# Post-norm tail reworked per row tile: bank order of the last matmuls, split mean squares, separate ready semaphores, per-tile output stores

A Trainium2 kernel in raw Bass, reviewed for correctness before it was run.

## The reference

~~~python
import math
import jax, jax.numpy as jnp
from jax import lax
import numpy as np
D_MODEL = 2048
BATCH = 1
SEQ = 256
DEPTH = 1
ATT_HEADS = 16
ATT_KV_HEADS = 4
ATT_HEAD_DIM = 64
ATT_GROUP = ATT_HEADS // ATT_KV_HEADS
WINDOW = 128
ATT_BLOCK = 128
M_HEADS = 4
M_QK_DIM = 128
M_V_DIM = 256
M_CHUNK = 64
CONV_WIDTH = 4
D_FF = 5632
EPS = 1e-6
ATT_Q = ATT_HEADS * ATT_HEAD_DIM
ATT_KV = ATT_KV_HEADS * ATT_HEAD_DIM
M_QK = M_HEADS * M_QK_DIM
M_V = M_HEADS * M_V_DIM
IN_SIZES = (ATT_Q, ATT_KV, ATT_KV, M_QK, M_QK, M_V, M_V, M_HEADS, M_HEADS, D_MODEL, D_MODEL)
D_IN = ATT_Q + 2 * ATT_KV + 2 * M_QK + 2 * M_V + 2 * M_HEADS + 2 * D_MODEL
kernel_name = "hybrid_swa_mlstm_macaron_block"
def rmsnorm(x, g):
    xf = x.astype(jnp.float32)
    y = xf * lax.rsqrt(jnp.mean(xf * xf, axis=-1, keepdims=True) + EPS)
    return (y * g.astype(jnp.float32)).astype(x.dtype)
def swiglu(x, wg, wu, wd):
    return (jax.nn.silu(x @ wg) * (x @ wu)) @ wd
def alibi_slopes(n):
    return jnp.exp2(-8.0 * jnp.arange(1, n + 1, dtype=jnp.float32) / n)
def split_columns(z):
    parts = []
    off = 0
    for size in IN_SIZES:
        parts.append(z[..., off:off + size])
        off += size
    return parts
def causal_depthwise_conv(x, w, b):
    S = x.shape[1]
    xp = jnp.pad(x, ((0, 0), (CONV_WIDTH - 1, 0), (0, 0)))
    y = xp[:, 0:S] * w[0]
    for j in range(1, CONV_WIDTH):
        y = y + xp[:, j:j + S] * w[j]
    return y + b
def sliding_window_attention(q, k, v, sinks):
    B, S = q.shape[0], q.shape[1]
    nb = S // ATT_BLOCK
    qb = q.reshape(B, nb, ATT_BLOCK, ATT_KV_HEADS, ATT_GROUP, ATT_HEAD_DIM)
    kb = k.reshape(B, nb, ATT_BLOCK, ATT_KV_HEADS, ATT_HEAD_DIM)
    vb = v.reshape(B, nb, ATT_BLOCK, ATT_KV_HEADS, ATT_HEAD_DIM)
    zpad = jnp.zeros_like(kb[:, :1])
    kk = jnp.concatenate([jnp.concatenate([zpad, kb[:, :-1]], axis=1), kb], axis=2)
    vv = jnp.concatenate([jnp.concatenate([zpad, vb[:, :-1]], axis=1), vb], axis=2)
    scale = 1.0 / math.sqrt(ATT_HEAD_DIM)
    s = jnp.einsum('bnqhgd,bnkhd->bnhgqk', qb, kk).astype(jnp.float32) * scale
    qi = jnp.arange(ATT_BLOCK)[:, None]
    kj = jnp.arange(2 * ATT_BLOCK)[None, :]
    dist = qi - kj + ATT_BLOCK
    blk = jnp.arange(nb)[:, None, None]
    valid = (dist >= 0) & (dist < WINDOW) & (blk * ATT_BLOCK + kj - ATT_BLOCK >= 0)
    slopes = alibi_slopes(ATT_HEADS).reshape(ATT_KV_HEADS, ATT_GROUP)
    s = s - slopes[None, None, :, :, None, None] * dist.astype(jnp.float32)[None, None, None, None]
    s = jnp.where(valid[None, :, None, None], s, -jnp.inf)
    sink = sinks.astype(jnp.float32).reshape(ATT_KV_HEADS, ATT_GROUP)[None, None, :, :, None, None]
    m = jnp.maximum(jnp.max(s, axis=-1, keepdims=True), sink)
    p = jnp.exp(s - m)
    p = p / (jnp.sum(p, axis=-1, keepdims=True) + jnp.exp(sink - m))
    o = jnp.einsum('bnhgqk,bnkhd->bnqhgd', p.astype(vv.dtype), vv)
    return o.reshape(B, S, ATT_Q)
def mlstm_chunkwise(q, k, v, i_pre, f_pre):
    B, S = q.shape[0], q.shape[1]
    nc = S // M_CHUNK
    L = M_CHUNK
    f32 = jnp.float32
    def chunks(t, d):
        return t.astype(f32).reshape(B, nc, L, M_HEADS, d).transpose(0, 3, 1, 2, 4)
    qc = chunks(q, M_QK_DIM)
    kc = chunks(k, M_QK_DIM) * (1.0 / math.sqrt(M_QK_DIM))
    vc = chunks(v, M_V_DIM)
    logi = i_pre.astype(f32).reshape(B, nc, L, M_HEADS).transpose(0, 3, 1, 2)
    logf = jax.nn.log_sigmoid(f_pre.astype(f32)).reshape(B, nc, L, M_HEADS).transpose(0, 3, 1, 2)
    b = jnp.cumsum(logf, axis=-1)
    b_last = b[..., -1]
    g = b_last[..., None] - b + logi
    def step(carry, xs):
        C, n, m = carry
        bl, gs, ks, vs = xs
        m_new = jnp.maximum(bl + m, jnp.max(gs, axis=-1))
        decay = jnp.exp(bl + m - m_new)
        w = jnp.exp(gs - m_new[..., None])
        C_new = decay[..., None, None] * C + jnp.einsum('bhl,bhlk,bhlv->bhkv', w, ks, vs)
        n_new = decay[..., None] * n + jnp.einsum('bhl,bhlk->bhk', w, ks)
        return (C_new, n_new, m_new), (C, n, m)
    init = (jnp.zeros((B, M_HEADS, M_QK_DIM, M_V_DIM), f32),
            jnp.zeros((B, M_HEADS, M_QK_DIM), f32),
            jnp.zeros((B, M_HEADS), f32))
    xs = (jnp.moveaxis(b_last, 2, 0), jnp.moveaxis(g, 2, 0), jnp.moveaxis(kc, 2, 0), jnp.moveaxis(vc, 2, 0))
    _, (C_in, n_in, m_in) = lax.scan(step, init, xs)
    C_in = jnp.moveaxis(C_in, 0, 2)
    n_in = jnp.moveaxis(n_in, 0, 2)
    m_in = jnp.moveaxis(m_in, 0, 2)
    a = b + m_in[..., None]
    D = b[..., :, None] - b[..., None, :] + logi[..., None, :]
    causal = jnp.tril(jnp.ones((L, L), dtype=bool))
    D = jnp.where(causal, D, -jnp.inf)
    m_t = jnp.maximum(a, jnp.max(D, axis=-1))
    inter_w = jnp.exp(a - m_t)
    P = jnp.einsum('bhcld,bhcsd->bhcls', qc, kc) * jnp.exp(D - m_t[..., None])
    num = jnp.einsum('bhcls,bhcsv->bhclv', P, vc) + inter_w[..., None] * jnp.einsum('bhcld,bhcdv->bhclv', qc, C_in)
    den = jnp.sum(P, axis=-1) + inter_w * jnp.einsum('bhcld,bhcd->bhcl', qc, n_in)
    h = num / jnp.maximum(jnp.abs(den), jnp.exp(-m_t))[..., None]
    return h.transpose(0, 2, 3, 1, 4).reshape(B, S, M_HEADS, M_V_DIM).astype(q.dtype)
def hybrid_mixer(u, w_in, conv_w, conv_b, attn_sinks, m_igate_b, m_fgate_b, m_head_g, w_attn_up, w_mlstm_up, w_out):
    B, S = u.shape[0], u.shape[1]
    aq, ak, av, mq, mk, mv, mo, mi, mf, ga, gm = split_columns(u @ w_in)
    att = sliding_window_attention(aq.reshape(B, S, ATT_HEADS, ATT_HEAD_DIM),
                                   ak.reshape(B, S, ATT_KV_HEADS, ATT_HEAD_DIM),
                                   av.reshape(B, S, ATT_KV_HEADS, ATT_HEAD_DIM), attn_sinks)
    qk = jax.nn.silu(causal_depthwise_conv(jnp.concatenate([mq, mk], axis=-1), conv_w, conv_b))
    h = mlstm_chunkwise(qk[..., :M_QK].reshape(B, S, M_HEADS, M_QK_DIM),
                        qk[..., M_QK:].reshape(B, S, M_HEADS, M_QK_DIM),
                        mv.reshape(B, S, M_HEADS, M_V_DIM), mi + m_igate_b, mf + m_fgate_b)
    h = rmsnorm(h, m_head_g.reshape(M_HEADS, M_V_DIM)).reshape(B, S, M_V)
    h = jax.nn.sigmoid(mo) * h
    y = jax.nn.sigmoid(ga) * (att @ w_attn_up) + jax.nn.sigmoid(gm) * (h @ w_mlstm_up)
    return y @ w_out
def setup_inputs(seed: int = 0) -> dict:
    key = jax.random.key(seed)
    ks = jax.random.split(key, 24)
    Ld = DEPTH
    def nrm(k, shape, scale):
        return jax.random.normal(k, shape, jnp.float32) * scale
    def gain(k, n):
        return 1.0 + 0.02 * jax.random.normal(k, (Ld, n), jnp.float32)
    dsc = D_MODEL ** -0.5
    fsc = D_FF ** -0.5
    return {
        "x": nrm(ks[0], (BATCH, SEQ, D_MODEL), 1.0),
        "ffn1_pre_g": gain(ks[1], D_MODEL),
        "ffn1_wg": nrm(ks[2], (Ld, D_MODEL, D_FF), dsc),
        "ffn1_wu": nrm(ks[3], (Ld, D_MODEL, D_FF), dsc),
        "ffn1_wd": nrm(ks[4], (Ld, D_FF, D_MODEL), fsc),
        "ffn1_post_g": gain(ks[5], D_MODEL),
        "mix_pre_g": gain(ks[6], D_MODEL),
        "w_in": nrm(ks[7], (Ld, D_MODEL, D_IN), dsc),
        "conv_w": nrm(ks[8], (Ld, CONV_WIDTH, 2 * M_QK), CONV_WIDTH ** -0.5),
        "conv_b": nrm(ks[9], (Ld, 2 * M_QK), 0.02),
        "attn_sinks": nrm(ks[10], (Ld, ATT_HEADS), 0.5),
        "m_igate_b": nrm(ks[11], (Ld, M_HEADS), 0.1),
        "m_fgate_b": jnp.linspace(3.0, 6.0, M_HEADS, dtype=jnp.float32)[None, :] + nrm(ks[12], (Ld, M_HEADS), 0.1),
        "m_head_g": gain(ks[13], M_V),
        "w_attn_up": nrm(ks[14], (Ld, ATT_Q, D_MODEL), ATT_Q ** -0.5),
        "w_mlstm_up": nrm(ks[15], (Ld, M_V, D_MODEL), M_V ** -0.5),
        "w_out": nrm(ks[16], (Ld, D_MODEL, D_MODEL), dsc),
        "mix_post_g": gain(ks[17], D_MODEL),
        "ffn2_pre_g": gain(ks[18], D_MODEL),
        "ffn2_wg": nrm(ks[19], (Ld, D_MODEL, D_FF), dsc),
        "ffn2_wu": nrm(ks[20], (Ld, D_MODEL, D_FF), dsc),
        "ffn2_wd": nrm(ks[21], (Ld, D_FF, D_MODEL), fsc),
        "ffn2_post_g": gain(ks[22], D_MODEL),
    }
def reference(x, ffn1_pre_g, ffn1_wg, ffn1_wu, ffn1_wd, ffn1_post_g, mix_pre_g, w_in, conv_w, conv_b,
              attn_sinks, m_igate_b, m_fgate_b, m_head_g, w_attn_up, w_mlstm_up, w_out, mix_post_g,
              ffn2_pre_g, ffn2_wg, ffn2_wu, ffn2_wd, ffn2_post_g):
    h = x
    for l in range(DEPTH):
        f = swiglu(rmsnorm(h, ffn1_pre_g[l]), ffn1_wg[l], ffn1_wu[l], ffn1_wd[l])
        h = h + 0.5 * rmsnorm(f, ffn1_post_g[l])
        y = hybrid_mixer(rmsnorm(h, mix_pre_g[l]), w_in[l], conv_w[l], conv_b[l], attn_sinks[l],
                         m_igate_b[l], m_fgate_b[l], m_head_g[l], w_attn_up[l], w_mlstm_up[l], w_out[l])
        h = h + rmsnorm(y, mix_post_g[l])
        f = swiglu(rmsnorm(h, ffn2_pre_g[l]), ffn2_wg[l], ffn2_wu[l], ffn2_wd[l])
        h = h + 0.5 * rmsnorm(f, ffn2_post_g[l])
    return h
_drawn_inputs = setup_inputs
def setup_inputs(seed=0):
    import zlib
    import numpy as np
    out = dict(_drawn_inputs(seed))
    spreads = {}
    factors = {'ffn1_pre_g': 2.901,
     'ffn1_post_g': 4.286,
     'conv_b': 5.032,
     'm_igate_b': 64.0,
     'm_head_g': 12.284,
     'mix_post_g': 11.02,
     'ffn2_pre_g': 19.41,
     'ffn2_post_g': 34.702,
     'attn_sinks': 5.657}
    for name, (base, spread) in spreads.items():
        noise = np.random.default_rng([zlib.crc32(name.encode()), seed]).standard_normal(out[name].shape)
        drawn = base * np.exp(spread * noise) if base else spread * noise
        out[name] = __import__('jax').numpy.asarray(drawn.astype(out[name].dtype))
    for name, factor in factors.items():
        out[name] = (out[name] * factor).astype(out[name].dtype)
    return out
~~~

## The kernel before

This version passed the check below.

Parts that the change does not touch are left out, as marked.

~~~python
from contextlib import ExitStack
import numpy as np
import concourse.bass as bass
from concourse import mybir
F32 = mybir.dt.float32
F32R = mybir.dt.float32r
ALU = mybir.AluOpType
ACT = mybir.ActivationFunctionType
AX = mybir.AxisListType
P = 128
EPS = 1e-6
MASKED = -1e30
def hybrid_layer(nc: bass.Bass, x, ffn1_pre_g, ffn1_wg, ffn1_wu, ffn1_wd, ffn1_post_g, mix_pre_g,
                 w_in, conv_w, conv_b, attn_sinks, m_igate_b, m_fgate_b, m_head_g, w_attn_up,
                 w_mlstm_up, w_out, mix_post_g, ffn2_pre_g, ffn2_wg, ffn2_wu, ffn2_wd, ffn2_post_g,
                 out):
    _, SEQ, D = x.shape
    F = ffn1_wg.shape[2]
    NT = SEQ // P
    ND = D // P
    NF = F // P
    COLS = 512
    NCB = D // COLS
    HEADS = attn_sinks.shape[1]
    KVH = 4
    GROUP = HEADS // KVH
    HD = 64
    MH = m_igate_b.shape[1]
    CONV = conv_w.shape[1]
    MQK = conv_w.shape[2] // 2
    QKD = MQK // MH
    MV = m_head_g.shape[1]
    VD = MV // MH
    ATT_Q, ATT_KV = HEADS * HD, KVH * HD
    assert NT == 2 and ND == 16 and NCB == 4 and QKD == P and VD == 2 * P and ATT_Q == MV == 1024
    HALF = 1024
    RAW = 4
    SPL = 4
    KC = 4
    BLOCK_CHUNKS = ND // KC
    NFB = F // COLS
    UP_CHUNKS = NFB * 2 * BLOCK_CHUNKS
    UPK = ATT_Q // P
    UP_BLOCK_CHUNKS = UPK // KC
    OFF_K = ATT_Q
    OFF_MQ = ATT_Q + 2 * ATT_KV
    OFF_MK = OFF_MQ + MQK
    OFF_MV = OFF_MK + MQK
    OFF_MO = OFF_MV + MV
    OFF_GATES = OFF_MO + MV
    OFF_GA = OFF_GATES + 2 * MH
    OFF_GM = OFF_GA + D
    IN_BLOCKS = ([("k", 0, OFF_K)] + [("q", j, j * COLS) for j in range(2)]
# ... lines 54 to 58 left out
    NIN = len(IN_BLOCKS)
    A_SLOT = NIN * 8
    M_SLOT = A_SLOT + NCB * 2 * UP_BLOCK_CHUNKS
    END_SLOT = M_SLOT + NCB * 2 * UP_BLOCK_CHUNKS
    C_UP = [0, 0]
    C_DOWN = [C_UP[0] + UP_CHUNKS, 0]
    C_MIX = C_DOWN[0] + NF
    C_OUT = C_MIX + END_SLOT // 2
    C_UP[1] = C_OUT + ND
    C_DOWN[1] = C_UP[1] + UP_CHUNKS
    H_MIX = 2 * C_MIX
    CBO = (3, 2, 0, 1)
    assert NCB == BLOCK_CHUNKS == 4
    PIECES = 2 + NCB - 1
    POOL_PIECES = NCB - 1
    def k_tile(q):
        return KC * CBO[q // 2] + 2 * (q % 2)
    QUAD = [(q, half) for q in range(RAW) for half in range(2)]
    EDGE_QUAD = [(q, half) for half in range(2) for q in range(RAW)]
    Y_END = [2 * (C_DOWN[0] + NF), 2 * (C_OUT + ND), 2 * (C_DOWN[1] + NF)]
    assert all(c % RAW == 0 for c in C_UP + C_DOWN + [C_MIX, C_OUT])
    T_DOWN = [0, NF + ND]
    T_OUT = NF
    def ends(b):
        return 8 * b + 7 if b < NIN else A_SLOT + 4 * (b - NIN) + 3
    def evac_slot(b):
        return ends(b) + 3
    EVAC_AT = {evac_slot(b): b for b in range(NIN + 2 * NCB)}
# ... lines 87 to 91 left out
    TURN_B = {8 * b + 9: b for b in (0, 1, 2, 3, 4)}
    TURN_COPY = {8 * b + 13: b for b in (0, 1, 2, 3, 4)}
    CONV_AT = {38 + 8 * q + c: (q, c) for q in range(2) for c in range(4)}
    SILU_AT = {43 + 8 * q: q for q in range(2)}
    G0 = 22
    NG = 2 * KVH
    SPLIT_SLOT = A_SLOT - SPL
    Y_BANK = (0, 2, 0, 6)
# ... lines 100 to 103 left out
    with ctx:
        def sb(name, shape, dt=F32, where=ctx):
            return where.enter_context(nc.sbuf_tensor(name, shape, dt))
        def sem(name):
            return ctx.enter_context(nc.semaphore(name))
# ... lines 109 to 147 left out
        G_PRE = [0, ND, 2 * ND]
        G_TAP = 3 * ND
        G_BIAS = G_TAP + CONV * 2 * MQK // P
        NROWS = G_BIAS + 2 * MQK // P
# ... lines 152 to 170 left out
        WTN = 3 * P
# ... lines 172 to 174 left out
        CP = SEQ + CONV - 1
# ... lines 176 to 182 left out
        ps = ctx.enter_context(nc.psum_tensor("ps", [P, 8, COLS], F32))
# ... lines 184 to 202 left out
        xs_lo_ready = sem("xs_lo_ready")
        y_bank = sem("y_bank")
        z_ready = sem("z_ready")
        z_scaled = sem("z_scaled")
        h_squared = sem("h_squared")
        h_ms = sem("h_ms")
        h_rstd = sem("h_rstd")
        y_squared = sem("y_squared")
        y_ms = sem("y_ms")
        y_rstd = sem("y_rstd")
        h_ready = sem("h_ready")
        h_ready_pool = sem("h_ready_pool")
        silu_ready = sem("silu_ready")
        prod_ready = sem("prod_ready")
        prod_turned = sem("prod_turned")
        hid_a = sem("hid_a")
        hid_v = sem("hid_v")
        act_step = sem("act_step")
        dve_step = sem("dve_step")
        wg_hi_ready = sem("wg_hi_ready")
# ... lines 223 to 273 left out
        WG = [ffn1_wg[0], ffn2_wg[0]]
        WU = [ffn1_wu[0], ffn2_wu[0]]
        WD = [ffn1_wd[0], ffn2_wd[0]]
# ... lines 277 to 280 left out
        def _(sp):
            def load_x(cb):
                c = slice(cb * COLS, (cb + 1) * COLS)
                sp.dma_start(h[:, :, c], x[0].rearrange("(t p) d -> p t d", p=P)[:, :, c]).then_inc(x_in[cb], 16)
            def load(c, slot, src, shape, first=False, after_rows=False):
                if after_rows:
                    sp.wait_ge(lo_ready, 2 * (c - slot) - RAW + 1 + slot)
                elif not first:
                    sp.wait_ge(lo_ready, 2 * c - 2 * RAW + 2)
                dst = raw[:, slot, :]
                if shape:
                    dst = dst.rearrange("p (k n) -> p k n", k=KC)
                if isinstance(c, int) and c == 0:
                    sp.dma_start(dst[:, 0:KC // 2, :], src[:, 0:KC // 2, :]).then_inc(first_half_in, 16)
                    dst, src = dst[:, KC // 2:, :], src[:, KC // 2:, :]
                sp.dma_start(dst, src).then_inc(raw_full[slot], 16)
            def by_columns(w, k0, col):
                return w.rearrange("(k p) n -> p k n", p=P)[:, k0:k0 + KC, bass.ds(col, COLS)]
# ... lines 299 to 306 left out
            def by_rows(w, base, n):
                for c in range(2 * RAW):
                    load(base + c, c % RAW, w[c * P:(c + 1) * P, :], False, after_rows=c >= RAW)
                with sp.Fori(2, n // RAW) as i:
                    for q in range(RAW):
                        load(base + i * RAW + q, q, w[bass.ds(i * (RAW * P) + q * P, P), :], False)
            sp.dma_start(rows[0:ND, :], ffn1_pre_g[0].rearrange("(k p) -> k p", p=P)).then_inc(gain_rows_in, 16)
            for e in range(2):
                up_block(e, 0, 0, first=True)
                with sp.Fori(0, NFB - 1) as i:
                    up_block(e, i + 1, i * COLS + COLS)
                by_rows(WD[e], C_DOWN[e], NF)
                if e == 0:
                    c = C_MIX
                    for _, _, col in IN_BLOCKS:
                        for q in range(BLOCK_CHUNKS):
                            load(c, c % RAW, by_columns(w_in[0], KC * CBO[q], col), True, after_rows=c < C_MIX + RAW)
                            c += 1
                    for w in (w_attn_up[0], w_mlstm_up[0]):
                        with sp.Fori(0, NCB // 2) as i:
                            for b in range(2):
                                for q in range(UP_BLOCK_CHUNKS):
                                    j = b * UP_BLOCK_CHUNKS + q
                                    load(c + i * 2 * UP_BLOCK_CHUNKS + j, j % RAW,
                                         by_columns(w, KC * q, i * (2 * COLS) + b * COLS), True)
                        c += NCB * UP_BLOCK_CHUNKS
                    by_rows(w_out[0], C_OUT, ND)
            for i, cb in enumerate(CBO):
                sp.wait_ge(h_ready, 2 * PIECES + i + 2)
                if i:
                    sp.wait_ge(h_ready_pool, 2 * POOL_PIECES + i)
                sp.dma_start(out[0].rearrange("(t p) d -> p t d", p=P)[:, :, cb * COLS:(cb + 1) * COLS],
                             h[:, :, cb * COLS:(cb + 1) * COLS]).then_inc(stored, 16)
            sp.wait_ge(stored, 16 * NCB)
        @block.gpsimd
        def _(pool):
            steps = [0]
            def step(ins):
                steps[0] += 1
                ins.then_inc(const_step, 1)
                pool.wait_ge(const_step, steps[0])
            step(pool.memset(ident[:, :], 0.0))
            step(pool.affine_select(out=ident[:, :], in_=ident[:, :], compare_op=ALU.not_equal, fill=1.0, base=0,
# ... lines 350 to 352 left out
            pool.wait_ge(hi_ready, 4)
            pool.dma_start(gain[:, :], ffn1_post_g.to_broadcast([P, D])).then_inc(gain_in, 16)
            with nc.allow_non_contiguous_dma(reason="a few gate columns and biases"):
                pool.dma_start(wg_raw[:, :, :], w_in[0].rearrange("(k p) n -> p k n", p=P)[:, :, OFF_GATES:OFF_GA]).then_inc(wg_in, 16)
# ... lines 357 to 367 left out
            step(pool.affine_select(out=future[:, :], in_=future[:, :], compare_op=ALU.is_ge, fill=MASKED, base=0,
                                    pattern=[[1, P]], channel_multiplier=-1))
            step(pool.memset(sel[:, :, :], 0.0))
            pool.affine_select(out=sel[:, :, :], in_=sel[:, :, :], compare_op=ALU.not_equal, fill=-1.0, base=0,
                               pattern=[[-1, MH], [0, P]], channel_multiplier=1).then_inc(const_ready, 1)
            def inverse_root(ms, dst, wait, count, done):
                pool.wait_ge(wait, count)
                pool.tensor_tensor(dst, ms, neg_half[:, 0:ms.shape[1]], ALU.pow).then_inc(done, 1)
            def post(p):
                inverse_root(ms_y, rs_y, y_ms, p + 1, y_rstd)
                pool.wait_ge(y_rstd, p + 1)
                pool.wait_ge(z_ready, (p + 1) * NCB * NT)
                for i, cb in enumerate(CBO[1:]):
                    c = slice(cb * COLS, (cb + 1) * COLS)
                    z_1 = z[:, 2 * cb + 1, :]
                    if p == 2:
                        pool.wait_ge(z_scaled, i + 1)
                    else:
                        step(pool.tensor_tensor(z_1, z_1, rs_y[:, 1:2].to_broadcast([P, COLS]), ALU.mult))
                    pool.tensor_tensor(h[:, 1, c], z_1, h[:, 1, c], ALU.add).then_inc(h_ready_pool, 1)
            pool.wait_ge(const_ready, 3)
            inverse_root(ms_h, rs_h, h_ms, 1, h_rstd)
            post(0)
            pool.wait_ge(h_ready, PIECES)
            pool.wait_ge(h_ready_pool, POOL_PIECES)
            pool.memset(mval[:, :, :, VD:VD + 1], 1.0).then_inc(ones_v, 1)
            pool.memset(conv_in[:, :, 0:CONV - 1], 0.0).then_inc(ones_v, 1)
            inverse_root(ms_h, rs_h, h_ms, 2, h_rstd)
            for b in range(NT):
                inverse_root(ms_m[:, b, :], rs_m[:, b, :], m_ms, b + 1, m_rstd)
            pool.wait_ge(att_split_lo, 4)
            pool.dma_start(gain[:, :], mix_post_g.to_broadcast([P, D])).then_inc(gain_in, 16)
            post(1)
            inverse_root(ms_h, rs_h, h_ms, 3, h_rstd)
            pool.wait_ge(z_ready, 2 * NCB * NT)
            pool.dma_start(gain[:, :], ffn2_post_g.to_broadcast([P, D])).then_inc(gain_in, 16)
            post(2)
        @block.scalar
        def _(act):
            steps = [0]
            def step(ins):
                steps[0] += 1
                ins.then_inc(act_step, 1)
                act.wait_ge(act_step, steps[0])
            def split_hi(H, half, slot, hw, raw_wait, first=False):
                if isinstance(H, int) and H < 2:
                    act.wait_ge((first_half_in, raw_full[0])[H], 16)
                elif half == 0:
                    act.wait_ge(raw_full[slot], raw_wait)
                if not first:
                    act.wait_ge(w_used, H - SPL + 1)
                act.activation(w_hi[:, hw, :], raw[:, slot, half * HALF:(half + 1) * HALF], ACT.Copy).then_inc(hi_ready, 1)
            def split_static(H, first=False):
                c = H // 2
                split_hi(H, H % 2, c % RAW, H % SPL, 16 * (c // RAW + 1), first)
            def turn_in(e, u):
                act.wait_ge(h_turned, e * ND // 2 + u + 1)
                for kk in range(2):
                    k = k_tile(u) + kk
                    ins = act.activation(x_hi[:, k, :], ps[:, 6 + u % 2, kk * SEQ:(kk + 1) * SEQ], ACT.Identity,
                                         scale=cols[:, G_PRE[e] + k:G_PRE[e] + k + 1])
                ins.then_inc(x_hi_ready, 1)
            def square_h(e, t):
                if e == 0 and t == 0:
                    for cb in range(NCB):
                        act.wait_ge(x_in[cb], 16)
                if e and t == 0:
                    act.wait_ge(h_ready, e * PIECES)
                    act.wait_ge(h_ready_pool, e * POOL_PIECES)
                act.activation(dropped[:, t * D:(t + 1) * D], h[:, t, :], ACT.Square,
                               accum_out=sq_h[:, t:t + 1]).then_inc(h_squared, 1)
            def squares_of_y(p, before_last=None):
                for bank in range(NCB * NT):
                    if bank == 0:
                        act.wait_ge(w_used, Y_END[p] - RAW)
                    elif bank == NCB * NT - 1:
                        if before_last:
                            before_last()
                        act.wait_ge(w_used, Y_END[p])
                    elif bank in (4, 6):
                        act.wait_ge(y_bank, 2 * p + bank // 2 - 1)
                    act.activation(dropped[:, bank * COLS:(bank + 1) * COLS], ps[:, bank, :], ACT.Square,
                                   accum_out=sq_y[:, bank % NT, bank // NT:bank // NT + 1]).then_inc(y_squared, 1)
            def begin(e, H0, split):
                if e:
                    squares_of_y(e - 1, lambda: split(0))
                else:
                    turn_in(e, 0)
                    split(0)
                    turn_in(e, 1)
                split(1)
                for u in range(ND // 2):
                    if e or u >= 2:
                        turn_in(e, u)
                    split(u + 2)
                    if u >= ND // 2 - NT:
                        square_h(e, u - (ND // 2 - NT))
# ... lines 465 to 475 left out
            def up_block(e, i, even, first, very_first=False):
                base = 4 if even else 0
                def split(j):
                    H = 2 * C_UP[e] + i * 4 * BLOCK_CHUNKS + j
# ... lines 480 to 494 left out
            def x_split(T, n, slot, phase):
                act.activation(x_hi[:, slot, :], src_tile(phase, n), ACT.Copy).then_inc(xs_hi_ready, 1)
            def rows_quad(base_c, T0, i, phase, e=None, beside=(), edge=False):
                for j, (q, half) in enumerate(EDGE_QUAD if edge else QUAD):
                    split_hi(2 * base_c + i * 2 * RAW + j, half, q, j % SPL, (i + base_c // RAW + 1) * 16)
# ... lines 500 to 531 left out
            def evacuate(b):
# ... lines 533 to 537 left out
                if kind == "k":
# ... lines 539 to 542 left out
                    act.activation(att_v[:, 0, :], ps[:, bank, ATT_KV:2 * ATT_KV], ACT.Identity,
                                   scale=rs_h[:, 0:1]).then_inc(ev_a, 1)
                elif kind in ("q", "mqk"):
                    act.wait_ge(stage_turned, b)
                    if kind == "q":
                        act.wait_ge(q_scale, 1)
                    act.activation(stage[:, 0, :], ps[:, bank, :], ACT.Identity,
                                   scale=(rs_q if kind == "q" else rs_h)[:, 0:1]).then_inc(ev_a, 1)
                elif kind == "mv":
                    act.activation(mval[:, 0, 2 * j:2 * j + 2, 0:VD], ps[:, bank, :].rearrange("p (h d) -> p h d", h=2),
                                   ACT.Identity, scale=rs_h[:, 0:1]).then_inc(ev_a, 1)
                else:
                    for t in range(NT):
# ... lines 556 to 567 left out
            def turned_tile(b, a):
# ... lines 569 to 572 left out
                return conv_in[:, 4 * (b - 3) + 2 * a:4 * (b - 3) + 2 * a + 2, CONV - 1:CP]
            def split(s):
                split_static(H_MIX + s)
            begin(1, H_MIX, split)
            act.wait_ge(h_rstd, 2)
            for s in range(END_SLOT):
# ... lines 579 to 586 left out
                if s == 27:
                    act.wait_ge(r_turned, 1)
                    act.activation(e_col, ps[:, 3, 0:16].rearrange("p (t k h) -> p t k h", t=NT, k=2)[:, :, 1, :],
                                   ACT.Exp, scale=-1.0).then_inc(e_cols, 1)
                if s in EVAC_AT:
                    evacuate(EVAC_AT[s])
# ... lines 593 to 605 left out
                if g is not None:
                    K = P * (g % 2 + 1)
# ... lines 608 to 647 left out
                if SPLIT_SLOT <= s < SPLIT_SLOT + 8:
                    q = s - SPLIT_SLOT
                    if q == 4:
                        act.wait_ge(mt_a, 1)
                        act.wait_ge(mt_v, 1)
                    src = att if q < 4 else m_T
                    k = k_tile(q)
                    act.activation(x_hi[:, k:k + 2, :], src[:, 2 * (q % 4):2 * (q % 4) + 2, :],
                                   ACT.Copy).then_inc(att_split, 1)
                for j in range(NCB - 2):
                    if s == evac_slot(NIN + NCB + j) + 3:
                        copy_y(j)
            rows_quad(C_OUT, T_OUT, 0, "out", beside={0: lambda: copy_y(NCB - 2), 5: lambda: copy_y(NCB - 1)}, edge=True)
            with act.Fori(1, ND // RAW - 1) as i:
                rows_quad(C_OUT, T_OUT, i, "out")
            rows_quad(C_OUT, T_OUT, ND // RAW - 1, "out", edge=True)
            swiglu(1)
            squares_of_y(2)
            act.wait_ge(y_rstd, 3)
            act.wait_ge(z_ready, 3 * NCB * NT)
            for cb in CBO[1:]:
                act.activation(z[:, 2 * cb + 1, :], z[:, 2 * cb + 1, :], ACT.Identity,
                               scale=rs_y[:, 1:2]).then_inc(z_scaled, 1)
        @block.vector
        def _(dve):
            steps = [0]
            def step(ins):
                steps[0] += 1
                ins.then_inc(dve_step, 1)
                dve.wait_ge(dve_step, steps[0])
            def split_lo(H, half, slot, hw):
                dve.wait_ge(hi_ready, H + 1)
                dve.tensor_tensor(w_lo[:, hw, :], raw[:, slot, half * HALF:(half + 1) * HALF],
                                  w_hi[:, hw, :].bitcast(F32), ALU.subtract).then_inc(lo_ready, 1)
            def turn_in_pair(e, u):
                dve.wait_ge(x_hi_ready, e * ND // 2 + u + 1)
                for kk in range(2):
                    k = k_tile(u) + kk
                    ins = dve.scalar_tensor_tensor(out=x_lo[:, k, :], in0=ps[:, 6 + u % 2, kk * SEQ:(kk + 1) * SEQ],
                                                   scalar=cols[:, G_PRE[e] + k:G_PRE[e] + k + 1],
                                                   in1=x_hi[:, k, :].bitcast(F32), op0=ALU.mult, op1=ALU.subtract)
                ins.then_inc(x_lo_ready, 1)
            def mean_square_h(e):
                dve.wait_ge(h_squared, 2 * e + 2)
                dve.tensor_scalar(ms_h, sq_h, 1.0 / D, EPS, ALU.mult, ALU.add).then_inc(h_ms, 1)
            def gain_y(p, bank):
                dve.wait_ge(y_squared, p * NCB * NT + bank + 1)
                c = bank // NT * COLS
                dve.tensor_tensor(z[:, bank, :], ps[:, bank, :], gain[:, c:c + COLS], ALU.mult).then_inc(z_ready, 1)
            def norm_y(p, factor, before_last=None):
                dve.wait_ge(gain_in, 16 * (p + 1))
                for bank in range(NCB * NT - 1):
                    gain_y(p, bank)
                if before_last:
                    before_last()
                dve.wait_ge(y_squared, (p + 1) * NCB * NT)
                step(dve.tensor_reduce(ms_y, sq_y, AX.X, ALU.add))
                dve.tensor_scalar(ms_y, ms_y, 1.0 / (D * factor * factor), EPS / (factor * factor), ALU.mult,
                                  ALU.add).then_inc(y_ms, 1)
                gain_y(p, NCB * NT - 1)
                dve.wait_ge(z_ready, (p + 1) * NCB * NT)
                dve.wait_ge(y_rstd, p + 1)
            def add_y(t, c0, n):
                cb, off = divmod(c0, COLS)
                return dve.scalar_tensor_tensor(out=h[:, t, c0:c0 + n], in0=z[:, 2 * cb + t, off:off + n],
                                                scalar=rs_y[:, t:t + 1], in1=h[:, t, c0:c0 + n],
                                                op0=ALU.mult, op1=ALU.add)
            def add_first(half):
                n = COLS // 2
                for t in range(NT):
                    ins = add_y(t, CBO[0] * COLS + half * n, n)
                ins.then_inc(h_ready, 1)
            def add_block(i):
                add_y(0, CBO[i] * COLS, COLS).then_inc(h_ready, 1)
            def begin(e, split, factor):
                if e:
                    norm_y(e - 1, factor, lambda: split(0))
                    add_first(0)
                    add_first(1)
                for u in range(ND // 2):
                    turn_in_pair(e, u)
                    if e and u < NCB - 1:
                        add_block(1 + u)
                    if e and u == 0:
                        split(1)
                    if not e or u >= 2:
                        split(u)
                mean_square_h(e)
            def gated(e, i, base, first=False):
                dve.wait_ge(w_used, 2 * C_UP[e] + i * 4 * BLOCK_CHUNKS + 4 * BLOCK_CHUNKS)
                dve.wait_ge(silu_ready, e * NFB + i + 1)
                if not first:
                    dve.wait_ge(prod_turned, e * NFB + i)
                for t in range(NT):
                    ins = dve.scalar_tensor_tensor(out=prod[:, t, :], in0=ps[:, base + 2 + t, :],
                                                   scalar=rs_h[:, t:t + 1], in1=silu[:, t, :],
                                                   op0=ALU.mult, op1=ALU.mult)
                ins.then_inc(prod_ready, 1)
            def copy_hidden(e, i, base):
# ... lines 747 to 749 left out
            def up_block(e, i, even, first):
                base = 4 if even else 0
                def split(j):
                    split_lo(2 * C_UP[e] + i * 4 * BLOCK_CHUNKS + j, j % 2, (j // 2) % RAW, j % SPL)
                if first:
                    begin(e and 2, split, 1.0)
                for j in range(ND // 2 if first else 0, 4 * BLOCK_CHUNKS):
# ... lines 757 to 759 left out
                    if j == 7 and not first:
                        copy_hidden(e, i - 1, 4 - base)
            def rows_quad(base_c, T0, i, phase, e=None, beside=(), edge=False):
                for j, (q, half) in enumerate(EDGE_QUAD if edge else QUAD):
                    split_lo(2 * base_c + i * 2 * RAW + j, half, q, j % SPL)
# ... lines 765 to 786 left out
            swiglu(0)
            def split(s):
                split_lo(H_MIX + s, s % 2, (s // 2) % RAW, s % SPL)
            begin(1, split, 0.5)
            dve.wait_ge(h_rstd, 2)
            dve.tensor_scalar(rs_q, rs_h, HD ** -0.5, None, ALU.mult).then_inc(q_scale, 1)
            dve.wait_ge(q_scale, 1)
            def evacuate(b):
# ... lines 795 to 799 left out
                if kind == "k":
# ... lines 801 to 804 left out
                    dve.tensor_scalar(att_v[:, 1, :], ps[:, bank + 1, ATT_KV:2 * ATT_KV], rs_h[:, 1:2], None,
                                      ALU.mult).then_inc(ev_v, 1)
                elif kind in ("q", "mqk"):
                    dve.wait_ge(stage_turned, b)
                    dve.tensor_scalar(stage[:, 1, :], ps[:, bank + 1, :], (rs_q if kind == "q" else rs_h)[:, 1:2],
                                      None, ALU.mult).then_inc(ev_v, 1)
                elif kind == "mv":
                    dve.tensor_scalar(mval[:, 1, 2 * j:2 * j + 2, 0:VD], ps[:, bank + 1, :].rearrange("p (h d) -> p h d", h=2),
                                      rs_h[:, 1:2], None, ALU.mult).then_inc(ev_v, 1)
                else:
                    c = slice(j * COLS, (j + 1) * COLS)
# ... lines 816 to 840 left out
            for s in range(END_SLOT):
                if s >= ND // 2:
                    split(s)
                if s == 13:
                    dve.wait_ge(gates_done, 1)
                    step(dve.tensor_copy(gates8, ps[0:2 * MH, 2, SEQ:2 * SEQ]))
                    dve.tensor_tensor(gates8, ps[0:2 * MH, 2, 0:SEQ], gates8, ALU.mult).then_inc(gates_ready, 1)
                if s == 17:
                    dve.wait_ge(gates_turned, 1)
# ... lines 850 to 854 left out
                if s == 21:
# ... lines 856 to 861 left out
                    step(dve.tensor_tensor_scan(f_R, ones[0:MH, :], i_r, 0.0, ALU.mult, ALU.max))
                    dve.tensor_tensor(l_m, F_, f_R, ALU.add).then_inc(rows_ready, 1)
                if s == 27:
                    dve.wait_ge(e_cols, 1)
# ... lines 866 to 888 left out
                if g is not None:
                    j, b = divmod(g, 2)
                    K = P * (b + 1)
# ... lines 892 to 907 left out
                if g is not None:
                    K = P * (g % 2 + 1)
# ... lines 910 to 914 left out
                    dve.tensor_tensor(pv, pv, st[:, 7, :].rearrange("p (h k) -> p h k", k=1).to_broadcast([P, GROUP, K]),
                                      ALU.mult).then_inc(normed, 1)
                g = group_at(s, 7)
                if g is not None and g % 2:
# ... lines 919 to 925 left out
                if s == 87:
# ... lines 927 to 930 left out
                    dve.tensor_copy(wt[:, :, P:2 * P], bc[:, :, P:2 * P])
                    dve.tensor_tensor(wt[:, :, 2 * P:3 * P], bc[:, :, P:2 * P], fut, ALU.add).then_inc(wt_arg, 1)
                if s == 93:
                    dve.wait_ge(m_scored, 1)
# ... lines 935 to 939 left out
                for b in range(NT):
# ... lines 941 to 953 left out
                    if s == 99 + 6 * b:
                        dve.wait_ge(m_squared, b + 1)
                        dve.tensor_scalar(ms_m[:, b, :], sq_m[:, b, :], 1.0 / VD, EPS, ALU.mult, ALU.add).then_inc(m_ms, 1)
                    if s == 101 + 6 * b:
                        dve.wait_ge(m_rstd, b + 1)
                        for hd in range(MH):
                            c = slice(hd * VD, (hd + 1) * VD)
                            ins = dve.scalar_tensor_tensor(out=smo[:, b, c], in0=m_h[:, b, c], scalar=rs_m[:, b, hd:hd + 1],
                                                           in1=smo[:, b, c], op0=ALU.mult, op1=ALU.mult)
                        ins.then_inc(m_rows, 1)
                if s == 115:
                    dve.wait_ge(m_turned, 1)
                    dve.tensor_copy(m_T[:, 4:8, :], ps[:, 2:4, :].rearrange("p a (c n) -> p (a c) n", c=2)).then_inc(mt_v, 1)
                if SPLIT_SLOT <= s < SPLIT_SLOT + 8:
                    q = s - SPLIT_SLOT
                    dve.wait_ge(att_split, q + 1)
                    src = att if q < 4 else m_T
                    k = k_tile(q)
                    dve.tensor_tensor(x_lo[:, k:k + 2, :], src[:, 2 * (q % 4):2 * (q % 4) + 2, :],
                                      x_hi[:, k:k + 2, :].bitcast(F32), ALU.subtract).then_inc(att_split_lo, 1)
                for j in range(NCB - 2):
                    if s == evac_slot(NIN + NCB + j) + 3:
                        copy_y(j)
            rows_quad(C_OUT, T_OUT, 0, "out", beside={0: lambda: copy_y(NCB - 2), 2: lambda: evacuate(NIN + 2 * NCB - 1),
                                                      5: lambda: copy_y(NCB - 1)}, edge=True)
            with dve.Fori(1, ND // RAW - 1) as i:
                rows_quad(C_OUT, T_OUT, i, "out")
            rows_quad(C_OUT, T_OUT, ND // RAW - 1, "out", edge=True)
            swiglu(1)
            norm_y(2, 0.5)
            add_first(0)
            add_first(1)
            for i in range(1, NCB):
                add_block(i)
        @block.tensor
        def _(pe):
            def three(dst, x_tile, t, w, n0, start, stop):
                xh = x_hi[:, x_tile, t * P:(t + 1) * P]
                pe.matmul(dst, xh, w_hi[:, w, n0:n0 + COLS], start=start, stop=False)
                pe.matmul(dst, xh, w_lo[:, w, n0:n0 + COLS], start=False, stop=False)
                return pe.matmul(dst, x_lo[:, x_tile, t * P:(t + 1) * P], w_hi[:, w, n0:n0 + COLS], start=False, stop=stop)
            def turn(dst, src):
                return pe.transpose(dst, src, ident[:, :])
            def turn_h(e, u):
                if e:
                    i = u // 2
                    pe.wait_ge(h_ready, (e - 1) * PIECES + (i + 2 if i else u + 1))
                    if i:
                        pe.wait_ge(h_ready_pool, (e - 1) * POOL_PIECES + i)
                elif u % 2 == 0:
                    pe.wait_ge(x_in[CBO[u // 2]], 16)
                if u >= 2:
                    pe.wait_ge(x_lo_ready, e * ND // 2 + u - 1)
                for kk in range(2):
                    for t in range(NT):
                        k = k_tile(u) + kk
                        n = kk * SEQ + t * P
                        ins = turn(ps[:, 6 + u % 2, n:n + P], h[:, t, k * P:(k + 1) * P])
                ins.then_inc(h_turned, 1)
            def begin(e, halves):
                turn_h(e, 0)
                turn_h(e, 1)
                for j in range(ND // 2):
                    pe.wait_ge(x_lo_ready, e * ND // 2 + j + 1)
                    halves(j, (lambda: turn_h(e, j + 2)) if j + 2 < ND // 2 else None)
            def turn_y(j):
                pe.wait_ge(y_ready, j + 1)
# ... lines 1021 to 1037 left out
            def up_block(e, i, even, first, old):
                base = 4 if even else 0
                def halves(j, between=None):
                    n, q = divmod(j, 8)
                    pe.wait_ge(lo_ready, 2 * C_UP[e] + i * 4 * BLOCK_CHUNKS + j + 1)
# ... lines 1043 to 1054 left out
                for j in range(ND // 2 if first else 0, 4 * BLOCK_CHUNKS):
# ... lines 1056 to 1061 left out
                    if j == 4 and not first:
                        turn_hidden(e, i - 1, 4 - base)
            def row_half(H, T, slot, w, half, start, stop):
                pe.wait_ge(lo_ready, H + 1)
                pe.wait_ge(xs_lo_ready, T + 1)
                for t in range(NT):
                    for c in range(2):
                        ins = three(ps[:, 4 * half + 2 * c + t, :], slot, t, w, c * COLS, start, stop)
                ins.then_inc(w_used, 1)
            def rows_quad(base_c, T0, i, first, before=()):
                for j, (q, half) in enumerate(EDGE_QUAD if first else QUAD):
                    if j in before:
                        before[j]()
                    row_half(2 * base_c + i * 2 * RAW + j, T0 + i * RAW + q, q, j % SPL, half,
                             first and q == 0, False)
            def last_rows_quad(base_c, T0, i):
                H = 2 * base_c + i * 2 * RAW
                for j, (q, half) in enumerate(EDGE_QUAD[:RAW]):
                    row_half(H + j, T0 + i * RAW + q, q, j % SPL, half, False, q == RAW - 1)
                for q in range(RAW):
                    pe.wait_ge(lo_ready, H + RAW + q + 1)
                    for t in range(NT):
                        ins = three(ps[:, 4 + t, :], q, t, q, 0, False, q == RAW - 1)
                ins.then_inc(y_bank, 1)
                for t in range(NT):
                    for q in range(RAW):
                        ins = three(ps[:, 6 + t, :], q, t, q, COLS, False, q == RAW - 1)
                        if t == 1:
                            ins.then_inc(w_used, 1)
                        elif q == RAW - 1:
                            ins.then_inc(y_bank, 1)
            def by_rows(base_c, T0, n, before):
                rows_quad(base_c, T0, 0, True, before)
                if n > 2 * RAW:
                    with pe.Fori(1, n // RAW - 1) as i:
                        rows_quad(base_c, T0, i, False)
                last_rows_quad(base_c, T0, n // RAW - 1)
# ... lines 1099 to 1115 left out
            def gates(s):
                if s == 4:
                    pe.wait_ge(wg_lo_ready, 1)
                for q in (2 * s - 8, 2 * s - 7):
                    for kk in range(2):
# ... lines 1121 to 1124 left out
                        pe.matmul(dst, wg_hi[:, k, :], x_lo[:, k, :], start=False, stop=False, skip_group_check=True)
            def in_half(s, between=None):
                if s < A_SLOT:
                    b, q = divmod(s, 8)
# ... lines 1129 to 1152 left out
            for s in range(ND // 2, END_SLOT):
# ... lines 1154 to 1189 left out
                if g is not None:
                    j, b = divmod(g, 2)
                    K = P * (b + 1)
# ... lines 1193 to 1204 left out
                if g is not None:
                    j, b = divmod(g, 2)
                    K = P * (b + 1)
# ... lines 1208 to 1284 left out
_INS = ["x", "ffn1_pre_g", "ffn1_wg", "ffn1_wu", "ffn1_wd", "ffn1_post_g", "mix_pre_g", "w_in", "conv_w", "conv_b",
        "attn_sinks", "m_igate_b", "m_fgate_b", "m_head_g", "w_attn_up", "w_mlstm_up", "w_out", "mix_post_g",
        "ffn2_pre_g", "ffn2_wg", "ffn2_wu", "ffn2_wd", "ffn2_post_g"]
def kernel(**inputs):
# ... lines 1289 to 1292 left out
    for name in _INS:
        a = np.ascontiguousarray(inputs[name])
        arrays[f"in_{name}"] = a
        args.append(nc.dram_tensor(f"in_{name}", a.shape, mybir.dt.from_np(a.dtype), kind="ExternalInput").ap())
    shape = np.shape(inputs["x"])
    args.append(nc.dram_tensor("out_y", shape, F32, kind="ExternalOutput").ap())
# ... lines 1299 to 1302 left out
~~~

## The change

The closing matmuls of each row-wise projection now finish every PSUM bank of row tile 0 before the last two of row tile 1. Tile 0's mean square, inverse root and first residual add can then start while tile 1 is still being multiplied. The single `h_ready` count becomes `h_ready_0` and `h_ready_1`. In the last phase the residual adds are shared out again between the Vector engine and the Pool engine, and the output is stored per tile and column block.

~~~diff
--- before.py
+++ after.py
@@ -68,10 +68,10 @@
     C_DOWN[1] = C_UP[1] + UP_CHUNKS
     H_MIX = 2 * C_MIX
     CBO = (3, 2, 0, 1)
     assert NCB == BLOCK_CHUNKS == 4
-    PIECES = 2 + NCB - 1
-    POOL_PIECES = NCB - 1
+    Y_BANKS = (0, 1, 2, 3, 4, 6, 5, 7)
+    assert NT == 2
     def k_tile(q):
         return KC * CBO[q // 2] + 2 * (q % 2)
     QUAD = [(q, half) for q in range(RAW) for half in range(2)]
     EDGE_QUAD = [(q, half) for half in range(2) for q in range(RAW)]
@@ -209,9 +209,10 @@
         h_rstd = sem("h_rstd")
         y_squared = sem("y_squared")
         y_ms = sem("y_ms")
         y_rstd = sem("y_rstd")
-        h_ready = sem("h_ready")
+        h_ready_0 = sem("h_ready_0")
+        h_ready_1 = sem("h_ready_1")
         h_ready_pool = sem("h_ready_pool")
         silu_ready = sem("silu_ready")
         prod_ready = sem("prod_ready")
         prod_turned = sem("prod_turned")
@@ -330,15 +331,19 @@
                                     load(c + i * 2 * UP_BLOCK_CHUNKS + j, j % RAW,
                                          by_columns(w, KC * q, i * (2 * COLS) + b * COLS), True)
                         c += NCB * UP_BLOCK_CHUNKS
                     by_rows(w_out[0], C_OUT, ND)
-            for i, cb in enumerate(CBO):
-                sp.wait_ge(h_ready, 2 * PIECES + i + 2)
-                if i:
-                    sp.wait_ge(h_ready_pool, 2 * POOL_PIECES + i)
-                sp.dma_start(out[0].rearrange("(t p) d -> p t d", p=P)[:, :, cb * COLS:(cb + 1) * COLS],
-                             h[:, :, cb * COLS:(cb + 1) * COLS]).then_inc(stored, 16)
-            sp.wait_ge(stored, 16 * NCB)
+            for t in range(NT):
+                for i, cb in enumerate(CBO):
+                    if t == 0:
+                        sp.wait_ge(h_ready_0, 2 * NCB + i + 1)
+                    elif i < NCB - 1:
+                        sp.wait_ge(h_ready_1, 2 * 2 + i + 2)
+                    else:
+                        sp.wait_ge(h_ready_pool, 2 * (NCB - 1) + 1)
+                    c = slice(cb * COLS, (cb + 1) * COLS)
+                    sp.dma_start(out[0, t * P:(t + 1) * P, c], h[:, t, c]).then_inc(stored, 16)
+            sp.wait_ge(stored, 16 * NT * NCB)
         @block.gpsimd
         def _(pool):
             steps = [0]
             def step(ins):
@@ -373,24 +378,26 @@
             def inverse_root(ms, dst, wait, count, done):
                 pool.wait_ge(wait, count)
                 pool.tensor_tensor(dst, ms, neg_half[:, 0:ms.shape[1]], ALU.pow).then_inc(done, 1)
             def post(p):
-                inverse_root(ms_y, rs_y, y_ms, p + 1, y_rstd)
-                pool.wait_ge(y_rstd, p + 1)
+                for t in range(NT):
+                    inverse_root(ms_y[:, t:t + 1], rs_y[:, t:t + 1], y_ms, NT * p + t + 1, y_rstd)
+                pool.wait_ge(y_rstd, NT * (p + 1))
                 pool.wait_ge(z_ready, (p + 1) * NCB * NT)
-                for i, cb in enumerate(CBO[1:]):
+                for cb in CBO[1:] if p < 2 else CBO[-1:]:
                     c = slice(cb * COLS, (cb + 1) * COLS)
                     z_1 = z[:, 2 * cb + 1, :]
                     if p == 2:
-                        pool.wait_ge(z_scaled, i + 1)
+                        pool.wait_ge(z_scaled, 1)
                     else:
                         step(pool.tensor_tensor(z_1, z_1, rs_y[:, 1:2].to_broadcast([P, COLS]), ALU.mult))
                     pool.tensor_tensor(h[:, 1, c], z_1, h[:, 1, c], ALU.add).then_inc(h_ready_pool, 1)
             pool.wait_ge(const_ready, 3)
             inverse_root(ms_h, rs_h, h_ms, 1, h_rstd)
             post(0)
-            pool.wait_ge(h_ready, PIECES)
-            pool.wait_ge(h_ready_pool, POOL_PIECES)
+            pool.wait_ge(h_ready_0, NCB)
+            pool.wait_ge(h_ready_1, 2)
+            pool.wait_ge(h_ready_pool, NCB - 1)
             pool.memset(mval[:, :, :, VD:VD + 1], 1.0).then_inc(ones_v, 1)
             pool.memset(conv_in[:, :, 0:CONV - 1], 0.0).then_inc(ones_v, 1)
             inverse_root(ms_h, rs_h, h_ms, 2, h_rstd)
             for b in range(NT):
@@ -431,22 +438,23 @@
                 if e == 0 and t == 0:
                     for cb in range(NCB):
                         act.wait_ge(x_in[cb], 16)
                 if e and t == 0:
-                    act.wait_ge(h_ready, e * PIECES)
-                    act.wait_ge(h_ready_pool, e * POOL_PIECES)
+                    act.wait_ge(h_ready_0, e * NCB)
+                    act.wait_ge(h_ready_1, e * 2)
+                    act.wait_ge(h_ready_pool, e * (NCB - 1))
                 act.activation(dropped[:, t * D:(t + 1) * D], h[:, t, :], ACT.Square,
                                accum_out=sq_h[:, t:t + 1]).then_inc(h_squared, 1)
             def squares_of_y(p, before_last=None):
-                for bank in range(NCB * NT):
+                for bank in Y_BANKS:
                     if bank == 0:
                         act.wait_ge(w_used, Y_END[p] - RAW)
-                    elif bank == NCB * NT - 1:
+                    elif bank == 7:
                         if before_last:
                             before_last()
                         act.wait_ge(w_used, Y_END[p])
-                    elif bank in (4, 6):
-                        act.wait_ge(y_bank, 2 * p + bank // 2 - 1)
+                    elif bank in (4, 5):
+                        act.wait_ge(y_bank, 2 * p + bank - 3)
                     act.activation(dropped[:, bank * COLS:(bank + 1) * COLS], ps[:, bank, :], ACT.Square,
                                    accum_out=sq_y[:, bank % NT, bank // NT:bank // NT + 1]).then_inc(y_squared, 1)
             def begin(e, H0, split):
                 if e:
@@ -662,13 +670,12 @@
                 rows_quad(C_OUT, T_OUT, i, "out")
             rows_quad(C_OUT, T_OUT, ND // RAW - 1, "out", edge=True)
             swiglu(1)
             squares_of_y(2)
-            act.wait_ge(y_rstd, 3)
+            act.wait_ge(y_rstd, 3 * NT)
             act.wait_ge(z_ready, 3 * NCB * NT)
-            for cb in CBO[1:]:
-                act.activation(z[:, 2 * cb + 1, :], z[:, 2 * cb + 1, :], ACT.Identity,
-                               scale=rs_y[:, 1:2]).then_inc(z_scaled, 1)
+            z_1 = z[:, 2 * CBO[-1] + 1, :]
+            act.activation(z_1, z_1, ACT.Identity, scale=rs_y[:, 1:2]).then_inc(z_scaled, 1)
         @block.vector
         def _(dve):
             steps = [0]
             def step(ins):
@@ -689,46 +696,54 @@
                 ins.then_inc(x_lo_ready, 1)
             def mean_square_h(e):
                 dve.wait_ge(h_squared, 2 * e + 2)
                 dve.tensor_scalar(ms_h, sq_h, 1.0 / D, EPS, ALU.mult, ALU.add).then_inc(h_ms, 1)
-            def gain_y(p, bank):
-                dve.wait_ge(y_squared, p * NCB * NT + bank + 1)
+            def gain_y(p, n):
+                bank = Y_BANKS[n]
+                dve.wait_ge(y_squared, p * NCB * NT + n + 1)
                 c = bank // NT * COLS
                 dve.tensor_tensor(z[:, bank, :], ps[:, bank, :], gain[:, c:c + COLS], ALU.mult).then_inc(z_ready, 1)
-            def norm_y(p, factor, before_last=None):
-                dve.wait_ge(gain_in, 16 * (p + 1))
-                for bank in range(NCB * NT - 1):
-                    gain_y(p, bank)
-                if before_last:
-                    before_last()
-                dve.wait_ge(y_squared, (p + 1) * NCB * NT)
-                step(dve.tensor_reduce(ms_y, sq_y, AX.X, ALU.add))
-                dve.tensor_scalar(ms_y, ms_y, 1.0 / (D * factor * factor), EPS / (factor * factor), ALU.mult,
+            def mean_square_y(p, t, factor):
+                dve.wait_ge(y_squared, p * NCB * NT + (6, 8)[t])
+                ms = ms_y[:, t:t + 1]
+                step(dve.tensor_reduce(ms, sq_y[:, t, :], AX.X, ALU.add))
+                dve.tensor_scalar(ms, ms, 1.0 / (D * factor * factor), EPS / (factor * factor), ALU.mult,
                                   ALU.add).then_inc(y_ms, 1)
-                gain_y(p, NCB * NT - 1)
-                dve.wait_ge(z_ready, (p + 1) * NCB * NT)
-                dve.wait_ge(y_rstd, p + 1)
             def add_y(t, c0, n):
                 cb, off = divmod(c0, COLS)
                 return dve.scalar_tensor_tensor(out=h[:, t, c0:c0 + n], in0=z[:, 2 * cb + t, off:off + n],
                                                 scalar=rs_y[:, t:t + 1], in1=h[:, t, c0:c0 + n],
                                                 op0=ALU.mult, op1=ALU.add)
-            def add_first(half):
-                n = COLS // 2
-                for t in range(NT):
-                    ins = add_y(t, CBO[0] * COLS + half * n, n)
-                ins.then_inc(h_ready, 1)
-            def add_block(i):
-                add_y(0, CBO[i] * COLS, COLS).then_inc(h_ready, 1)
+            def add_block(t, i):
+                add_y(t, CBO[i] * COLS, COLS).then_inc((h_ready_0, h_ready_1)[t], 1)
+            def norm_y(p, factor, early, before_last=None):
+                dve.wait_ge(gain_in, 16 * (p + 1))
+                for n in range(6):
+                    gain_y(p, n)
+                mean_square_y(p, 0, factor)
+                dve.wait_ge(z_ready, p * NCB * NT + 6)
+                dve.wait_ge(y_rstd, NT * p + 1)
+                add_block(0, 0)
+                gain_y(p, 6)
+                for i in range(1, early):
+                    add_block(0, i)
+                if before_last:
+                    before_last()
+                mean_square_y(p, 1, factor)
+                gain_y(p, 7)
+                for i in range(early, NCB) if p == 2 else ():
+                    add_block(0, i)
+                dve.wait_ge(z_ready, (p + 1) * NCB * NT)
+                dve.wait_ge(y_rstd, NT * (p + 1))
+                for half in range(2):
+                    add_y(1, CBO[0] * COLS + half * COLS // 2, COLS // 2).then_inc(h_ready_1, 1)
             def begin(e, split, factor):
                 if e:
-                    norm_y(e - 1, factor, lambda: split(0))
-                    add_first(0)
-                    add_first(1)
+                    norm_y(e - 1, factor, 1, lambda: split(0))
                 for u in range(ND // 2):
                     turn_in_pair(e, u)
                     if e and u < NCB - 1:
-                        add_block(1 + u)
+                        add_block(0, 1 + u)
                     if e and u == 0:
                         split(1)
                     if not e or u >= 2:
                         split(u)
@@ -979,13 +994,11 @@
             with dve.Fori(1, ND // RAW - 1) as i:
                 rows_quad(C_OUT, T_OUT, i, "out")
             rows_quad(C_OUT, T_OUT, ND // RAW - 1, "out", edge=True)
             swiglu(1)
-            norm_y(2, 0.5)
-            add_first(0)
-            add_first(1)
-            for i in range(1, NCB):
-                add_block(i)
+            norm_y(2, 0.5, NCB - 1)
+            for i in range(1, NCB - 1):
+                add_block(1, i)
         @block.tensor
         def _(pe):
             def three(dst, x_tile, t, w, n0, start, stop):
                 xh = x_hi[:, x_tile, t * P:(t + 1) * P]
@@ -996,11 +1009,13 @@
                 return pe.transpose(dst, src, ident[:, :])
             def turn_h(e, u):
                 if e:
                     i = u // 2
-                    pe.wait_ge(h_ready, (e - 1) * PIECES + (i + 2 if i else u + 1))
+                    pe.wait_ge(h_ready_0, (e - 1) * NCB + i + 1)
                     if i:
-                        pe.wait_ge(h_ready_pool, (e - 1) * POOL_PIECES + i)
+                        pe.wait_ge(h_ready_pool, (e - 1) * (NCB - 1) + i)
+                    else:
+                        pe.wait_ge(h_ready_1, (e - 1) * 2 + u + 1)
                 elif u % 2 == 0:
                     pe.wait_ge(x_in[CBO[u // 2]], 16)
                 if u >= 2:
                     pe.wait_ge(x_lo_ready, e * ND // 2 + u - 1)
@@ -1079,15 +1094,15 @@
                 for j, (q, half) in enumerate(EDGE_QUAD[:RAW]):
                     row_half(H + j, T0 + i * RAW + q, q, j % SPL, half, False, q == RAW - 1)
                 for q in range(RAW):
                     pe.wait_ge(lo_ready, H + RAW + q + 1)
-                    for t in range(NT):
-                        ins = three(ps[:, 4 + t, :], q, t, q, 0, False, q == RAW - 1)
+                    for c in range(2):
+                        ins = three(ps[:, 4 + 2 * c, :], q, 0, q, c * COLS, False, q == RAW - 1)
                 ins.then_inc(y_bank, 1)
-                for t in range(NT):
+                for c in range(2):
                     for q in range(RAW):
-                        ins = three(ps[:, 6 + t, :], q, t, q, COLS, False, q == RAW - 1)
-                        if t == 1:
+                        ins = three(ps[:, 5 + 2 * c, :], q, 1, q, c * COLS, False, q == RAW - 1)
+                        if c == 1:
                             ins.then_inc(w_used, 1)
                         elif q == RAW - 1:
                             ins.then_inc(y_bank, 1)
             def by_rows(base_c, T0, n, before):
~~~

## The check

The check is the build for the chip, then a run in the instruction-level simulator with its race detector on. The run must end, and the outputs must be finite and agree with the reference within bounds. The ways it can end:

A. it passes
B. a data race: two accesses to the same memory (SBUF, PSUM or DRAM) that nothing orders, a PSUM bank conflict among them
C. a semaphore race: a wait that different increments can meet, or an increment or clear that is not ordered with a wait and can change what the wait sees
D. deadlock or hang: instructions wait on each other for ever, whether the build finds the cycle, the simulator stops, or the run times out
E. NaN or inf turns up in an output or on the way
F. wrong values: finite, but they differ from the reference by more than the check allows
G. a read of memory that was never written or still holds another tile's data, or an access out of bounds
H. the build refuses the kernel: no space, an operand or instruction that the hardware rules do not allow, or a check of the builder such as low-precision accumulation
I. the chip stops the program with an error

## The review, before the run

The bank index is 2*cb + t, so tile 0 owns banks 0, 2, 4, 6 and tile 1 owns 1, 3, 5, 7.

**PE tail and PSUM.** The q loop of `last_rows_quad` now writes `ps[:, 4 + 2 * c, :]` with t=0 and `n0 = c*COLS`. It then writes `ps[:, 5 + 2 * c, :]` with t=1. Both agree with `row_half`'s `4 * half + 2 * c + t`. Per phase, `y_bank` rises once after bank 6 and once after bank 5, and `w_used` rises four times on bank 7.
- `squares_of_y` waits 2p+1 at bank 4, which also covers bank 6. It waits 2p+2 at bank 5 (`2 * p + bank - 3`) and `Y_END[p]` at bank 7. These match, and ACT never reads a bank that PE is still writing.
- Weight slot q is released by bank 7's matmul, after banks 4, 6 and 5 have used it. ACT's early `split(0)` needs `w_used >= Y_END-3`, which is bank 7, q=0. That is safe.

**Squares to gains.** `gain_y` maps n through the same `Y_BANKS` and waits `y_squared` at 8p+n+1. After six squares the finished banks are 0, 1, 2, 3, 4, 6, so all of `sq_y[:, 0, :]` is written. ACT's later writes go to `sq_y[:, 1, 2]` and `sq_y[:, 1, 3]`, which are different bytes. Tile 1 waits for 8.

**Mean square and root.** `y_ms` and `y_rstd` now rise twice per phase. Pool waits `NT * p + t + 1`. DVE waits 2p+1 and then 2p+2, and ACT waits 6 at the end. DVE's second `y_ms` increment comes after it has waited for the first root, so the increments are ordered. Pool writes `rs_y[:, 1:2]` while DVE reads column 0 only. The `step` between reduce and scale remains.

**z hazards on DVE.** `add_block(0, 0)` reads z bank 6, which is n=5, after `z_ready >= 8p+6`. In phase 2 the early blocks read banks 4 and 0, then bank 2, all inside the first six. Tile 1's adds follow `z_ready >= 8(p+1)`.

**h_ready counts.**
- `h_ready_0`: phases 0 and 1 give 1 in `norm_y` plus 3 in `begin`, so 4. Phase 2 gives 1+2+1 = 4.
- `h_ready_1`: 2, 2, then 2+2, ending at 8.
- `h_ready_pool`: 3, 3, 1, ending at 7.
- Stores wait 9 to 12 on `h_ready_0`, 6, 7, 8 on `h_ready_1`, and 7 on `h_ready_pool`. Each is reached when that block is complete. `stored` ends at 16*8 = 128, with only one wait, for the total.

**Transposes over old y banks.** This place deserves the least trust, because `h_ready_0` can now rise before banks 5 and 7 are read. `turn_h(e, 0)` writes bank 6 and `turn_h(e, 1)` writes bank 7. However, both also wait `h_ready_1 >= (e-1)*2+u+1`. DVE raises that only after `z_ready` reaches 8(p+1), so every gain read is finished. The later `halves` follow in PE order. The columns match too: u=0 and u=1 are the two halves of block 3, and blocks 2, 0, 1 follow with Pool's same order.

**Phase 2 sharing.** Pool adds tile 1 of block 1 only, after ACT's single `z_scaled`. ACT scales z bank 3, which DVE never reads as an add operand. DVE takes tile 1 of blocks 3, 2 and 0. No `h` bytes are written twice.

**Deadlock.** DVE's new wait on the first root needs only Pool, which sits in `post(p)` on `y_ms`. ACT's `split(0)` needs only PE progress and loaded weights. No cycle appears.

**Reuse between phases.** Pool's memsets and ACT's `square_h` wait for all three new counters, the equivalent of the old two. The reads of `ms_y` and `sq_y` are closed before the next phase.

**Shapes and numerics.** `[P,4]` reduces to `[P,1]`, and `neg_half[:, 0:1]` fits. The four partial sums per tile and the factor are unchanged. The store is a `[128,512]` slice on both sides.

What remains is the part not shown: a possible alias of `dropped` or `z`, or a leftover use of a removed name. Every visible use is replaced, and each per-bank write in `dropped` still precedes the matching write in `z`.

Chances: A 89%, B 4%, C 1%, D 2%, E 0.5%, F 1.5%, G 0.5%, H 1%, I 0.5%.

Forecast: A.

## The result

The version passed the check.

## Why

The change passes because each early start on row tile 0 is paired with a count that covers the banks it reads. Bank 2*cb + t belongs to block cb and tile t.

**Bank order across PE, ACT and DVE.** `last_rows_quad` closes banks 4 and 6, then raises `y_bank`. It closes bank 5 and raises `y_bank` again, then raises `w_used` on each of the four steps of bank 7. ACT follows `Y_BANKS = (0, 1, 2, 3, 4, 6, 5, 7)` and waits `2 * p + bank - 3`, which is 2p+1 before bank 4 and 2p+2 before bank 5. With the old PE loop kept, the first increment would have covered banks 4 and 5. ACT could then have squared bank 6 while PE was still accumulating into it.

**The first mean square.** `(6, 8)[t]` makes DVE wait for six squares, which are banks 0, 1, 2, 3, 4 and 6. All four tile 0 entries of `sq_y` are then written. In plain bank order the sixth square would be bank 5, and bank 6's entry could still be unwritten in phase 0 and left over from the earlier phase afterwards.

**Root handshake.** DVE raises `y_ms` for tile 1 only after it has waited `y_rstd >= NT * p + 1`. Pool's `NT * p + t + 1` therefore meets the intended increment. The tile 1 root uses column 1 of `ms_y` and `rs_y`, and the tile 0 adds that may overlap it read column 0 of `rs_y`.

**Transposes over the old result.** `h_ready_0` can rise before banks 5 and 7 have been read. `turn_h(e, 0)` and `turn_h(e, 1)` write banks 6 and 7, and they also wait `h_ready_1` for `(e - 1) * 2 + u + 1`. DVE raises that semaphore only after `dve.wait_ge(z_ready, (p + 1) * NCB * NT)`, so every square and gain is done. Without this wait, PE could read tile 1 of `h` before its add and write bank 7 while ACT or DVE still read it.

**Weight buffers.** ACT's early `split(0)` needs `w_used` at `Y_END[p] - 3`, the q=0 step of bank 7. Banks 4, 6 and 5 have all used slot 0 by then.

**Stores.** `h_ready_0` grows by 4 in each phase to 12. `h_ready_1` grows by 2, 2 and 4 to 8, and `h_ready_pool` by 3, 3 and 1 to 7. The tile 0 stores wait for 9, 10, 11 and 12. The first three tile 1 stores wait for 6, 7 and 8, and the last waits for 7 on the Pool count. An off-by-one low could have stored a block before its add was finished. One above a final total would have hung.

**Phase 2 sharing.** ACT scales z bank 3 and Pool adds it as tile 1 of block 1. DVE adds tile 1 of blocks 3, 2 and 0, so no block is added twice or missed.

The check shows only the final verdict of each version. The slips above are not run, no time gain is shown, and buffer placement in the left-out lines is not settled.

## On a chip

The Trainium skill's PSUM page says that two engines in one bank and quadrant at once raise an error and can return wrong data; the visible waits keep PE, ACT and DVE apart by bank here, but no chip run is shown. Whether finishing tile 0 first shortens the tail on a chip is also not shown.

## The review in hindsight

The forecast was right. The deciding step was asking what keeps `turn_h` off banks that are still being read, now that `h_ready_0` can rise early. The review closed it with the second wait on `h_ready_1`, which DVE raises only after all eight gains.

Mapping the six-square count to banks 0, 1, 2, 3, 4 and 6 settled the mean square, and summing each semaphore over the three phases settled the stores' wait counts.

The closing remark that each write in `dropped` "still precedes the matching write in `z`" is true but limited. The order of the two writes is visible, through the wait on `y_squared`. Whether the buffers share memory is not, so the remark neither confirms nor excludes an alias. It did not affect the outcome.

## What to carry to other kernels

When the order in which banks finish is changed, map every count that waits on them back to bank numbers in the writer and in each reader. When one ready semaphore is split so that part of the work can start early, list what the old single count also protected, such as reuse of the source banks, and find the new wait that covers it. Sum the increments per phase for each new semaphore and compare them with the final waits.
